# A change to a kernel

A Trainium2 kernel in Tile. Each change is traced through the code before it is run; then its result is given, and at the end why.

## The inputs

From the reference program:

~~~python
D_MODEL = 2048
BATCH = 1
SEQ = 256
DEPTH = 1
GRID_W = 64
PLE_DIM = 256
D_ATTN = D_MODEL // 2
D_CONV = D_MODEL - D_ATTN
N_HEADS = 8
HEAD_DIM = D_ATTN // N_HEADS
N_CONV_GROUPS = 8
CONV_W = 3
WIN_ROWS_MAX = 8
WIN_COLS = 16
D_FF = 5632
RMS_EPS = 1e-6
D_IN = 3 * D_ATTN + 3 * D_CONV
kernel_name = 'hybrid_natten_shortconv_macaron_block'
_first_inputs = setup_inputs
_narrow_inputs = setup_inputs
~~~

The reference program's inputs, by name, type and shape:

~~~text
x: float32 [1, 256, 2048]
p: float32 [1, 1, 256, 256]
ffn1_norm: float32 [1, 2048]
ffn1_wg: float32 [1, 2048, 5632]
ffn1_wu: float32 [1, 2048, 5632]
ffn1_wd: float32 [1, 5632, 2048]
mix_norm: float32 [1, 2048]
w_in: float32 [1, 2048, 6144]
rpb: float32 [1, 8, 15, 31]
conv_w: float32 [1, 3, 1024]
conv_b: float32 [1, 1024]
attn_out_norm: float32 [1, 1024]
conv_out_norm: float32 [1, 1024]
w_out: float32 [1, 2048, 2048]
ffn2_norm: float32 [1, 2048]
ffn2_wg: float32 [1, 2048, 5632]
ffn2_wu: float32 [1, 2048, 5632]
ffn2_wd: float32 [1, 5632, 2048]
ple_norm: float32 [1, 2048]
ple_w_gate: float32 [1, 2048, 2048]
ple_w_proj: float32 [1, 256, 2048]
final_norm: float32 [2048]
~~~

## The kernel

This version passes the check below. Parts that the changes do not touch are left out, as marked.

~~~python
from collections import deque
from contextlib import ExitStack
from functools import partial
import concourse.bass as bass
import concourse.tile as tile
from concourse import mybir
from concourse.masks import make_identity
from concourse._compat import with_exitstack
F32 = mybir.dt.float32
F32R = mybir.dt.float32r
BF16 = mybir.dt.bfloat16
AF = mybir.ActivationFunctionType
ALU = mybir.AluOpType
AX = mybir.AxisListType
PSUM = bass.MemoryType.PSUM
P = 128
D = 2048
DFF = 5632
KT = D // P
NC = D // 512
SEQ = 256
EPS = 1e-6
SCALE = 128.0 ** -0.5
NWARM = 9
COL = dict(ffn1=0, mix=16, ffn2=32, ple=48, attn=64, conv=72, cb=80, cw=88)
NCOL = 112
@with_exitstack
def block_kernel(ctx, tc, x, xT, pT, cols, fin, bias, mask,
                 wg1, ws1, wu1, wd1, win, wout, wg2, ws2, wu2, wd2, wpg, wpp, out):
    nc = tc.nc
    cpool = ctx.enter_context(tc.tile_pool(name="const", bufs=1))
    wpool = ctx.enter_context(tc.tile_pool(name="weights", bufs=1))
    work = ctx.enter_context(tc.tile_pool(name="work", bufs=2))
    small = ctx.enter_context(tc.tile_pool(name="small", bufs=4))
    psum = ctx.enter_context(tc.tile_pool(name="psum", bufs=2, space=PSUM))
    def act(out, in_, func=AF.Copy, **kw):
        nc.scalar.activation(out=out, in_=in_, func=func, **kw)
    stt = nc.vector.scalar_tensor_tensor
    tt = nc.vector.tensor_tensor
    def f(ap):
        return ap.bitcast(F32)
    col = cpool.tile([P, NCOL], F32, name="col")
    nc.sync.dma_start(out=col, in_=cols)
    ident = cpool.tile([P, P], F32, name="ident")
    make_identity(nc, ident)
    warm = cpool.tile([P, 1], F32, name="warm")
    nc.gpsimd.memset(warm, 1.0)
    act(warm, warm, AF.Silu)
    warm2 = work.tile([P, 512], BF16, tag="junk", name="warm2", bufs=1)
    nc.vector.memset(warm2, 0.0)
    wps = psum.tile([P, 512], F32, tag="tr", name="warm_ps")
    for i in range(NWARM):
        nc.tensor.matmul(wps, lhsT=warm2[:, 0:P], rhs=warm2, start=i == 0, stop=i == NWARM - 1)
    mhalf = cpool.tile([P, 8], F32, name="mhalf")
    nc.gpsimd.memset(mhalf, -0.5)
    h = [cpool.tile([P, D], F32, name=f"h{t}") for t in range(2)]
    aTh = [cpool.tile([P, 4, SEQ], F32R, name=f"aTh{c}") for c in range(4)]
    aTl = [cpool.tile([P, 4, SEQ], F32R, name=f"aTl{c}") for c in range(4)]
    banks = dict(wide=True, unit=0, tr=0)
    def tr_ps(name):
        banks["tr"] += 1
        tag = "pb" if banks["wide"] and banks["tr"] % 2 else "tr"
        return psum.tile([P, 512], F32, tag=tag, name=name)
    def unit_ps(name):
        banks["unit"] += 1
        tag = "pa" if banks["wide"] and banks["unit"] % 2 else "mm"
        return [psum.tile([P, 512], F32, tag=tag, name=f"{name}_{t}") for t in range(2)]
    def big(j, name):
        return (work.tile([P, 4, SEQ], F32R, tag=f"gh{j}", name=name + "h", bufs=1),
                work.tile([P, 4, SEQ], F32R, tag=f"gl{j}", name=name + "l", bufs=1))
    def wk(name):
        return work.tile([P, 512], F32, tag="wk", name=name, bufs=WK)
    WK = 10
    def raw_tile(name):
        return wpool.tile([P, 1024], F32, tag="raw", name=f"raw_{name}", bufs=8)
    def fetch(src, name):
        raw = raw_tile(name)
        nc.sync.dma_start(out=raw, in_=src)
        return raw
    def split(raw, name, parts=1):
        hi = wpool.tile([P, 1024], F32R, tag="whi", name=f"whi_{name}", bufs=5)
        lo = wpool.tile([P, 1024], F32R, tag="wlo", name=f"wlo_{name}", bufs=5)
        n = 1024 // parts
        for i in range(parts):
            sl = slice(i * n, (i + 1) * n)
            act(hi[:, sl], raw[:, sl])
            tt(out=lo[:, sl], in0=raw[:, sl], in1=f(hi[:, sl]), op=ALU.subtract)
        return hi, lo
    def mm3(ps, xh, xl, wh, wl, first, last):
        nc.tensor.matmul(ps, lhsT=xh, rhs=wh, start=first, stop=False)
        nc.tensor.matmul(ps, lhsT=xh, rhs=wl, start=False, stop=False)
        nc.tensor.matmul(ps, lhsT=xl, rhs=wh, start=False, stop=last)
    queue = deque()
    def pump(n=1):
        for _ in range(min(n, len(queue))):
            queue.popleft()()
    def pieces(w, n, name, lhs, flush_at=None, starting=False, hook=None, out=None):
        ps = unit_ps(name)
        if out is not None:
            out["pg"] = ps
        ng = 4 if flush_at is not None else len(lhs)
        for g in range(ng):
            if g == flush_at:
                pump(len(queue))
            if hook is not None:
                hook(g)
            xh, xl = lhs[g]
            for s in range(2):
                nm = f"{name}_{g}_{s}"
                src = w[n, g][:, s * 1024:(s + 1) * 1024]
                if starting:
                    raw = raw_tile(nm)
                    m = 1 if g == 0 else 2
                    for i in range(0, 2, m):
                        load_xT(g, 2 * s + i, m)
                        isl = slice(i * 512, (i + m) * 512)
                        nc.sync.dma_start(out=raw[:, isl], in_=src[:, isl])
                else:
                    raw = fetch(src, nm)
                hi, lo = split(raw, nm, 2 if starting else 1)
                for j in range(2):
                    k = s * 2 + j
                    kk = g * 4 + k
                    for t in range(2):
                        tsl = slice(t * P, (t + 1) * P)
                        mm3(ps[t], xh[:, k, tsl], xl[:, k, tsl],
                            hi[:, j * 512:(j + 1) * 512], lo[:, j * 512:(j + 1) * 512],
                            kk == 0, kk == ng * 4 - 1)
                pump()
                yield
        return ps
    def unit(*a, **kw):
        g = pieces(*a, **kw)
        while True:
            try:
                next(g)
            except StopIteration as e:
                return e.value
    aT = list(zip(aTh, aTl))
    def split_ps(ps, hi, lo):
        act(hi, ps)
        tt(out=lo, in0=ps, in1=f(hi), op=ALU.subtract)
    stats = {}
    nslot = {}
    def square_stat(which, i, t, o=None, n=512):
        if o is None:
            o = i * 512
        if (which, t) not in stats:
            stats[which, t] = small.tile([P, 5], F32, tag=f"ss{t}", name=f"ss_{which}_{t}", bufs=2)
            nslot[which, t] = 0
        nslot[which, t] += 1
        junk = work.tile([P, 512], F32, tag="junk", name=f"junk_{which}_{i}_{t}", bufs=1)
        act(junk[:, 0:n], h[t][:, o:o + n], AF.Square, accum_out=stats[which, t][:, i:i + 1])
    def rstd_of(which, only=None):
        nm = f"{which}_{only}"
        tsel = (0, 1) if only is None else (only,)
        n = len(tsel)
        s = small.tile([P, n], F32, tag="sm", name=f"sm_{nm}")
        for i, t in enumerate(tsel):
            nc.vector.tensor_reduce(out=s[:, i:i + 1], in_=stats[which, t][:, 0:nslot[which, t]],
                                    op=ALU.add, axis=AX.X)
        s2 = small.tile([P, n], F32, tag="sm2", name=f"sm2_{nm}")
        nc.vector.tensor_scalar(out=s2, in0=s, scalar1=1.0 / D, scalar2=EPS,
                                op0=ALU.mult, op1=ALU.add)
        r = small.tile([P, n], F32, tag="rstd", name=f"rstd_{nm}", bufs=4)
        nc.gpsimd.tensor_tensor(out=r, in0=s2, in1=mhalf[:, 0:n], op=ALU.pow)
        return r
    def next_aT(which, c, p):
        ps = tr_ps(f"trh_{which}_{c}_{p}")
        for kk in range(2):
            k = p * 2 + kk
            for t in range(2):
                nc.tensor.transpose(ps[:, kk * 256 + t * P:kk * 256 + (t + 1) * P],
                                    h[t][:, c * 512 + k * P:c * 512 + (k + 1) * P], ident)
        for kk in range(2):
            k = p * 2 + kk
            g = col[:, COL[which] + c * 4 + k:COL[which] + c * 4 + k + 1]
            act(aTh[c][:, k, :], ps[:, kk * 256:(kk + 1) * 256], scale=g)
            stt(out=aTl[c][:, k, :], in0=ps[:, kk * 256:(kk + 1) * 256], scalar=g,
                in1=f(aTh[c][:, k, :]), op0=ALU.mult, op1=ALU.subtract)
    def finish_chunk(which, c):
        for p in range(2):
            queue.append(partial(next_aT, which, c, p))
        if which == "ffn2" and c < 2:
            queue.append(partial(factors, which, c))
        for t in range(2):
            square_stat(which, c, t)
    xraw = {}
    def load_xT(c, k0, n):
        if c not in xraw:
            xraw[c] = work.tile([P, 4, SEQ], F32, tag="y", name=f"xT_{c}", bufs=2)
        raw = xraw[c]
        nc.sync.dma_start(out=raw[:, k0:k0 + n, :],
                          in_=xT[c].rearrange("p (k s) -> p k s", k=4)[:, k0:k0 + n, :])
        for k in range(k0, k0 + n):
            g = col[:, c * 4 + k:c * 4 + k + 1]
            act(aTh[c][:, k, :], raw[:, k, :], scale=g)
            stt(out=aTl[c][:, k, :], in0=raw[:, k, :], scalar=g, in1=f(aTh[c][:, k, :]),
                op0=ALU.mult, op1=ALU.subtract)
    def load_x(g):
        if g in (1, 2):
            t = g - 1
            nc.sync.dma_start(out=h[t], in_=x[t * P:(t + 1) * P, :])
            for c in range(4):
                square_stat("ffn1", c, t)
    def transpose_pair(z, p, name):
        ps = tr_ps(f"{name}_{p}")
        for kk in range(2):
            for t in range(2):
                nc.tensor.transpose(ps[:, kk * 256 + t * P:kk * 256 + (t + 1) * P],
                                    z[t][:, (p * 2 + kk) * P:(p * 2 + kk + 1) * P], ident)
        return ps.rearrange("p (k s) -> p k s", k=2)
    def pair_major(z, p, name, dst):
        hi, lo = dst
        tp = transpose_pair(z, p, name)
        split_ps(tp, hi[:, 2 * p:2 * p + 2, :], lo[:, 2 * p:2 * p + 2, :])
    SF = []
    homes = dict(ffn1=("v", "g2", "g3", "y"), ffn2=("v", "y", "g2", "g3"))
    pairs = dict(v=("vh", "vl"), y=("y", "y"), g2=("gh2", "gl2"), g3=("gh3", "gl3"))
    def factors(nm, c, raw=None):
        if c == 0:
            del SF[:]
        tags = pairs[homes[nm][c]]
        sh, sl = [work.tile([P, 4, 2, P], F32R, tag=tags[i], name=f"{nm}s{'hl'[i]}{c}",
                            bufs=2 if tags[i] == "y" else 1) for i in range(2)]
        SF.append((sh, sl))
        a = raw_tile(f"{nm}sa{c}")
        if raw is None:
            tt(out=a, in0=f(aTh[c].rearrange("p k s -> p (k s)")),
               in1=f(aTl[c].rearrange("p k s -> p (k s)")), op=ALU.add)
        else:
            for k in range(4):
                act(a[:, k * SEQ:(k + 1) * SEQ], raw[:, k, :],
                    scale=col[:, c * 4 + k:c * 4 + k + 1])
        a = a.rearrange("p (k e t s) -> p k e t s", k=2, e=2, t=2)
        v = raw_tile(f"{nm}sv{c}").rearrange("p (i k s) -> p i k s", i=4, k=2)
        tt(out=v[:, 0], in0=a[:, :, 0, 1], in1=a[:, :, 1, 1], op=ALU.subtract)
        tt(out=v[:, 2], in0=a[:, :, 0, 1], in1=a[:, :, 0, 0], op=ALU.subtract)
        tt(out=v[:, 1], in0=a[:, :, 1, 1], in1=v[:, 2], op=ALU.subtract)
        tt(out=v[:, 3], in0=a[:, :, 1, 0], in1=v[:, 1], op=ALU.subtract)
        act(sh, v)
        tt(out=sl, in0=v, in1=f(sh), op=ALU.subtract)
    def aux(i, k):
        c, j = k // 2, k % 2
        return SF[c][0][:, i - 1, j, :], SF[c][1][:, i - 1, j, :]
    def quad(r, o, k):
        c, j = k // 2, (k % 2) * 2 + o
        return aTh[c][:, j, r * P:(r + 1) * P], aTl[c][:, j, r * P:(r + 1) * P]
    class Pair:
        def __init__(self, nm, w, i, rstd):
            self.nm, self.w, self.i, self.rstd = f"{nm}s{i}", w, i, rstd
        def mm(self, q, x, w, k):
            xh, xl = x
            mm3(self.q[q], xh, xl, w[0], w[1], k == 0, k == 7)
        def step(self, n):
            if n < 8:
                if n == 0:
                    self.q = {q: psum.tile([P, 512], F32, tag=tag, name=f"{self.nm}q{q}")
                              for q, tag in ((7, "pa"), (2, "pa"), (6, "pb"), (4, "pb"))}
                r = [fetch(self.w[self.i, n, h_], f"{self.nm}_{n}_{h_}") for h_ in range(2)]
                b12, b21, b11, b22 = [r[h_][:, j * 512:(j + 1) * 512]
                                      for h_ in range(2) for j in range(2)]
                tt(out=b12, in0=b12, in1=b22, op=ALU.add)
                tt(out=b11, in0=b12, in1=b11, op=ALU.add)
                tt(out=b22, in0=b11, in1=b21, op=ALU.add)
                u = [split(r[h_], f"{self.nm}_{n}_{h_}") for h_ in range(2)]
                for q, x, h_, j in ((7, aux(3, n), 0, 0), (2, quad(0, 1, n), 0, 1),
                                    (6, aux(2, n), 1, 0), (4, quad(1, 1, n), 1, 1)):
                    self.mm(q, x, [z[:, j * 512:(j + 1) * 512] for z in u[h_]], n)
                return
            if n == 8:
                self.q = {q: psum.tile([P, 512], F32, tag=tag, name=f"{self.nm}q{q}")
                          for q, tag in ((1, "pa"), (5, "pa"), (3, "pb"))}
            k0 = 2 * (n - 8)
            rs = [fetch(self.w[self.i, k0, 1], f"{self.nm}_{n}_0")]
            t1 = raw_tile(f"{self.nm}_{n}_t")
            nc.sync.dma_start(out=t1.rearrange("p (k c) -> p k c", k=2),
                              in_=self.w[self.i, k0:k0 + 2, 0, :, 0:512].rearrange("k p c -> p k c"))
            rs.append(fetch(self.w[self.i, k0 + 1, 1], f"{self.nm}_{n}_1"))
            us = []
            for d in range(2):
                us.append(split(rs[d], f"{self.nm}_{n}_{d}"))
                sl = slice(d * 512, (d + 1) * 512)
                tt(out=t1[:, sl], in0=t1[:, sl], in1=rs[d][:, 0:512], op=ALU.add)
            us.append(split(t1, f"{self.nm}_{n}_t"))
            for d in range(2):
                u = [[z[:, j * 512:(j + 1) * 512] for z in us[d]] for j in range(2)]
                self.mm(1, quad(0, 0, k0 + d), u[0], k0 + d)
                self.mm(3, aux(4, k0 + d), u[1], k0 + d)
            for d in range(2):
                self.mm(5, aux(1, k0 + d), [z[:, d * 512:(d + 1) * 512] for z in us[2]], k0 + d)
        def half(self):
            q = self.q
            self.c = [wk(f"{self.nm}c{i}") for i in range(4)]
            c11, c12, c21, c22 = self.c
            act(c12, q[6])
            act(c11, q[2])
            tt(out=c22, in0=q[7], in1=c12, op=ALU.add)
            tt(out=c21, in0=q[4], in1=c22, op=ALU.subtract)
        def whole(self):
            q = self.q
            c11, c12, c21, c22 = self.c
            x = wk(f"{self.nm}x")
            act(x, q[1])
            tt(out=c11, in0=c11, in1=x, op=ALU.add)
            tt(out=c21, in0=c21, in1=x, op=ALU.add)
            tt(out=x, in0=q[5], in1=x, op=ALU.subtract)
            tt(out=c22, in0=c22, in1=x, op=ALU.add)
            tt(out=c12, in0=c12, in1=x, op=ALU.add)
            tt(out=c12, in0=q[3], in1=c12, op=ALU.add)
            for i, z in enumerate(self.c):
                act(z, z, AF.Silu, scale=self.rstd[:, i // 2:i // 2 + 1])
    def swiglu(nm, nxt, wg, ws, wu, wd, first):
        pend = []
        gate = {}
        def combine(u, pr, sched):
            banks["wide"] = pr is None
            if pr is None:
                while pend:
                    pend.pop()()
                for _ in u:
                    pass
                return
            for n, cnt in enumerate(sched):
                for i in range(cnt):
                    next(u, None)
                    while pend:
                        pend.pop()()
                pr.step(n)
                if n == 7:
                    pend.append(pr.half)
                if n == 11:
                    pend.append(pr.whole)
            for _ in u:
                assert False
        def up(fc, g, j):
            pu = yield from pieces(wu, fc, f"{nm}u{fc}", aT,
                                   hook=load_x if first and fc == 0 else None)
            if fc == 0:
                gate["rstd"] = rstd_of(nm)
                for t in range(2):
                    act(g[t], gate["pg"][t], AF.Silu, scale=gate["rstd"][:, t:t + 1])
            for t in range(2):
                stt(out=g[t], in0=pu[t], scalar=gate["rstd"][:, t:t + 1], in1=g[t],
                    op0=ALU.mult, op1=ALU.mult)
            dst = big(j, f"{nm}g{fc}")
            for p in range(2):
                queue.append(partial(pair_major, g, p, f"{nm}gT{fc}", dst))
            return dst
        def down(c0, gs, last):
            for c in range(4):
                po = yield from pieces(wd[:, c0:c0 + len(gs)], c, f"{nm}d{c0}_{c}", gs)
                for t in range(2):
                    hs = h[t][:, c * 512:(c + 1) * 512]
                    stt(out=hs, in0=po[t], scalar=0.5, in1=hs, op0=ALU.mult, op1=ALU.add)
                if last:
                    finish_chunk(nxt, c)
        def opening():
            if not first:
                gate["pg"] = yield from pieces(wg, 0, f"{nm}g0", aT)
            g = [wk(f"{nm}sg0_{t}") for t in range(2)]
            dst = yield from up(0, g, 0)
            yield
            pump(len(queue))
            yield
            yield from down(0, [dst], False)
        def period(i, pr):
            gs = []
            for j in range(2):
                gs.append((yield from up(1 + 2 * i + j, [pr.c[j], pr.c[2 + j]], j)))
            yield from down(1 + 2 * i, gs, i == 4)
        if first:
            banks["wide"] = True
            for n, _ in enumerate(pieces(wg, 0, f"{nm}g0", aT, starting=True, out=gate)):
                if n % 2:
                    factors(nm, n // 2, xraw[n // 2])
            sched = [2, 2, 1, 1, 1, 1, 1, 1, 2, 2, 2, 2]
        else:
            queue.append(partial(factors, nm, 2))
            queue.append(partial(factors, nm, 3))
            sched = [4, 3, 2, 3, 2, 2, 1, 1, 2, 2, 2, 2]
        pr = Pair(nm, ws, 0, None)
        combine(opening(), pr, sched)
        pr.rstd = gate["rstd"]
        for i in range(5):
            nx = Pair(nm, ws, i + 1, gate["rstd"]) if i < 4 else None
            combine(period(i, pr), nx, [2] * 8 + [4] * 4)
            pr = nx
        banks["wide"] = True
    swiglu("ffn1", "mix", wg1, ws1, wu1, wd1, True)
    rstd = rstd_of("mix")
    def evict_scaled(ps, name):
        z = []
        for t in range(2):
            zt = wk(f"{name}_{t}")
            act(zt, ps[t], scale=rstd[:, t:t + 1])
            z.append(zt)
        return z
    def group_norm(y, gcol, j, slot, name):
        yn = [None, None]
        def normalise(t):
            ps = tr_ps(f"yt_{name}_{t}")
            ss = small.tile([P, 4], F32, tag="gs", name=f"gs_{name}_{t}")
            for g in range(4):
                gsl = slice(g * P, (g + 1) * P)
                nc.tensor.transpose(ps[:, gsl], y[:, g, t * P:(t + 1) * P], ident)
            junk = work.tile([P, 512], F32, tag="junk", name=f"gj_{name}_{t}", bufs=1)
            for g in range(4):
                gsl = slice(g * P, (g + 1) * P)
                act(junk[:, gsl], ps[:, gsl], AF.Square, accum_out=ss[:, g:g + 1])
            s2 = small.tile([P, 4], F32, tag="gs2", name=f"gs2_{name}_{t}")
            nc.vector.tensor_scalar(out=s2, in0=ss, scalar1=1.0 / 128, scalar2=EPS,
                                    op0=ALU.mult, op1=ALU.add)
            r = small.tile([P, 4], F32, tag="gr", name=f"gr_{name}_{t}")
            nc.gpsimd.tensor_tensor(out=r, in0=s2, in1=mhalf[:, 0:4], op=ALU.pow)
            yn[t] = wk(f"yn_{name}_{t}")
            tt(out=yn[t].rearrange("p (g c) -> p g c", g=4),
               in0=ps.rearrange("p (g c) -> p g c", g=4),
               in1=r.unsqueeze(2).broadcast_to([P, 4, P]), op=ALU.mult)
        def gained(p):
            if p == 0:
                mixed[slot] = big(j, f"m_{name}")
            mh, ml = mixed[slot]
            tp = transpose_pair(yn, p, f"yn_{name}")
            for i in range(2):
                k = p * 2 + i
                g = col[:, gcol + k:gcol + k + 1]
                act(mh[:, k, :], tp[:, i, :], scale=g)
                stt(out=ml[:, k, :], in0=tp[:, i, :], scalar=g, in1=f(mh[:, k, :]),
                    op0=ALU.mult, op1=ALU.subtract)
        def both():
            normalise(0)
            normalise(1)
        return [both, lambda: None, partial(gained, 0), partial(gained, 1)]
    msk = cpool.tile([P, 64], F32, name="msk")
    nc.sync.dma_start(out=msk, in_=mask)
    mixed = [None] * 4
    def head_major(z, j, name, dst):
        def step(p):
            if p == 0:
                dst.append(big(j, name))
            pair_major(z, p, f"{name}T", dst[0])
        queue.append(partial(step, 0))
        queue.append(partial(step, 1))
    def attention(c):
# ... lines 446 to 451 left out
        y = work.tile([P, 4, SEQ], F32, tag="y", name=f"ya{c}", bufs=2)
        def scores(pr, t):
            nm = f"{c}_{pr}_{t}"
            (qh, ql), (kh, kl) = qd[0], kd[0]
            bm = work.tile([P, 512], F32, tag="bm", name=f"bm_{nm}", bufs=2)
# ... lines 457 to 469 left out
            mx = small.tile([P, 2], F32, tag="mx", name=f"mx_{nm}")
            nc.vector.tensor_reduce(out=mx, in_=s.rearrange("p (a b) -> p a b", a=2),
                                    op=ALU.max, axis=AX.X, negate=True)
            z = small.tile([P, 2], F32, tag="z", name=f"z_{nm}")
# ... lines 474 to 476 left out
            rz = small.tile([P, 2], F32, tag="rz", name=f"rz_{nm}")
# ... lines 478 to 482 left out
        def probT(hd):
            pr, i = hd // 2, hd % 2
            ps = tr_ps(f"pT_{c}_{hd}")
            for kt in range(2):
                for t in range(2):
                    nc.tensor.transpose(ps[:, kt * 256 + t * P:kt * 256 + (t + 1) * P],
                                        prob[pr, t][:, i * 256 + kt * P:i * 256 + (kt + 1) * P],
                                        ident)
            ph = work.tile([P, 512], F32R, tag="ph", name=f"ph_{c}_{hd}", bufs=2)
            pl = work.tile([P, 512], F32R, tag="pl", name=f"pl_{c}_{hd}", bufs=2)
            split_ps(ps, ph, pl)
            phl[hd] = ph, pl
# ... lines 495 to 507 left out
        queue.extend(partial(scores, pr, t) for pr in range(2) for t in range(2))
        pv = unit(win, 4 + c, f"v{c}", aT)
        vh = work.tile([P, 2, 512], F32R, tag="vh", name=f"vh{c}", bufs=1)
        vl = work.tile([P, 2, 512], F32R, tag="vl", name=f"vl{c}", bufs=1)
# ... lines 512 to 521 left out
    def conv(c):
        zc = evict_scaled(unit(win, 8 + c, f"c{c}", aT), f"c{c}")
        pu = unit(win, 10 + c, f"u{c}", aT)
# ... lines 525 to 527 left out
        y = work.tile([P, 4, SEQ], F32, tag="y", name=f"yc{c}", bufs=2)
        def w(j, g):
            o = COL["cw"] + j * 8 + c * 4 + g
            return col[:, o:o + 1]
        def taps(p):
            tp = transpose_pair(zc, p, f"cu{c}")
            for i in range(2):
                g = p * 2 + i
                act(y[:, g, :], tp[:, i, :], AF.Identity, scale=w(1, g),
                    bias=col[:, COL["cb"] + c * 4 + g:COL["cb"] + c * 4 + g + 1])
                stt(out=y[:, g, 1:], in0=tp[:, i, 0:SEQ - 1], scalar=w(0, g), in1=y[:, g, 1:],
                    op0=ALU.mult, op1=ALU.add)
                stt(out=y[:, g, 0:SEQ - 1], in0=tp[:, i, 1:], scalar=w(2, g),
                    in1=y[:, g, 0:SEQ - 1], op0=ALU.mult, op1=ALU.add)
        def gate(p):
            tp = transpose_pair(zb, p, f"zb{c}")
            tt(out=y[:, 2 * p:2 * p + 2, :], in0=tp, in1=y[:, 2 * p:2 * p + 2, :], op=ALU.mult)
        queue.extend(partial(taps, p) for p in range(2))
# ... lines 546 to 553 left out
        po = unit(wout, c, f"o{c}", mixed, flush_at=3 if c == 0 else 4)
# ... lines 555 to 559 left out
    rstd = rstd_of("ple")
    praw = wk("praw").rearrange("p (k s) -> p k s", k=2)
    nc.sync.dma_start(out=praw, in_=pT.rearrange("p (k s) -> p k s", k=2))
    pTh = work.tile([P, 512], F32R, tag="ph", name="pTh", bufs=2).rearrange("p (k s) -> p k s", k=2)
    pTl = work.tile([P, 512], F32R, tag="pl", name="pTl", bufs=2).rearrange("p (k s) -> p k s", k=2)
    act(pTh, praw)
    tt(out=pTl, in0=praw, in1=f(pTh), op=ALU.subtract)
    gfin = [work.tile([P, 1024], F32, tag=f"gl{i}", name=f"gfin{i}", bufs=1) for i in range(2)]
    for i in range(2):
        nc.sync.dma_start(out=gfin[i], in_=fin[i].broadcast_to([P, 1024]))
    hgt = [work.tile([P, 1024], F32, tag=f"gh{i}", name=f"hg{i}", bufs=1) for i in range(4)]
    hg = [[hgt[t * 2 + c // 2][:, (c % 2) * 512:(c % 2 + 1) * 512] for c in range(4)]
          for t in range(2)]
    def ple_sig(t, i, n, pgate):
        s = wk(f"sig{i}_{t}")[:, 0:n]
        act(s, pgate, AF.Sigmoid, scale=rstd[:, t:t + 1])
        return s
    def ple_add(t, i, o, n, s, proj):
        tt(out=s, in0=s, in1=proj, op=ALU.mult)
        hs = h[t][:, o:o + n]
        tt(out=hs, in0=hs, in1=s, op=ALU.add)
        square_stat("fin", i, t, o, n)
    for c in range(4):
        hi, lo = split(fetch(wpp[c // 2][:, (c % 2) * 1024:(c % 2 + 1) * 1024], f"ppr{c}"), f"pp{c}")
# ... lines 584 to 589 left out
        pr = []
# ... lines 591 to 601 left out
    pg = unit_ps("pg3")
    pgb = tr_ps("pg3_b")
    late = []
    for g in range(4):
        xh, xl = aT[g]
# ... lines 607 to 626 left out
    for a, b, c_, d, kk in late:
        mm3(pg[0], a[:, 0:P], b[:, 0:P], c_, d, False, kk == 15)
    for o, dst in ((0, pg[1]), (256, pgb)):
        for a, b, c_, d, kk in late:
            mm3(dst[:, 0:256], a[:, P:], b[:, P:], c_[:, o:o + 256], d[:, o:o + 256],
                False, kk == 15)
    def finish(t):
        r = rstd_of("fin", t)
        for c in range(3):
            if c == 1:
                nc.vector.tensor_scalar_mul(hg[t][c], hg[t][c], r)
            else:
                act(hg[t][c], hg[t][c], scale=r)
            nc.sync.dma_start(out=out[t * P:(t + 1) * P, c * 512:(c + 1) * 512], in_=hg[t][c])
        stt(out=hg[t][3], in0=h[t][:, 1536:], scalar=r, in1=gfin[1][:, 512:],
            op0=ALU.mult, op1=ALU.mult)
        nc.sync.dma_start(out=out[t * P:(t + 1) * P, 1536:], in_=hg[t][3])
    ple_add(0, 3, 1536, 512, ple_sig(0, 3, 512, pg[0]), pr[0])
    sa = ple_sig(1, 3, 256, pg[1][:, 0:256])
# ... lines 646 to 650 left out
def kernel(x, p, ffn1_norm, ffn1_wg, ffn1_wu, ffn1_wd, mix_norm, w_in, rpb, conv_w, conv_b,
# ... lines 652 to 656 left out
    def tiles(w):
        w = np.asarray(w)[0]
        k, n = w.shape
        return np.ascontiguousarray(
            w.reshape(k // 512, 4, P, n // 512, 512).transpose(3, 0, 2, 1, 4)
        ).reshape(n // 512, k // 512, P, 2048)
    def quads(w):
        w = np.asarray(w)[0][:, 512:]
        return np.ascontiguousarray(
            w.reshape(8, 2, P, 5, 2, 512)[:, (0, 1, 0, 1), :, :, (1, 0, 0, 1)]
            .reshape(2, 2, 8, P, 5, 512).transpose(4, 2, 0, 3, 1, 5)).reshape(5, 8, 2, P, 1024)
    def kmajor(a):
        a = np.asarray(a)
        c = a.shape[1] // 512
        return np.ascontiguousarray(
            a.T.reshape(c, 4, P, SEQ).transpose(0, 2, 1, 3)).reshape(c, P, 4 * SEQ)
    def colv(v):
        return np.asarray(v).reshape(-1, P).T
# ... lines 675 to 688 left out
    st = np.clip(c64 - 8, 0, 48)
# ... lines 690 to 709 left out
    args = [nc.dram_tensor(f"in_{n}", a.shape, mybir.dt.from_np(a.dtype),
                           kind="ExternalInput").ap() for n, a in arrays.items()]
    args.append(nc.dram_tensor("out_0", (SEQ, D), F32, kind="ExternalOutput").ap())
# ... lines 713 to 717 left out
~~~

## The check

Each version is built for the chip and then run in the instruction-level simulator with its race detector on. The run must end, and the outputs must be finite and agree with the reference within bounds. A version can fail by a data race, a semaphore race, a deadlock, NaN or inf, wrong values, a read of memory that it has not written, or a refusal by the build. The simulator fills memory that was never written with NaN and refuses most reads of bytes that still belong to an earlier tile. Tile gives a tile its slot at its first write; tiles of one tag take their slots in the order in which the code first writes them, while other ready work may be reordered; a deadlock over slots is found when the kernel is built.

## Change 1, to the kernel above

~~~diff
--- before.py
+++ after.py
@@ -61,9 +61,9 @@
         banks["tr"] += 1
         tag = "pb" if banks["wide"] and banks["tr"] % 2 else "tr"
         return psum.tile([P, 512], F32, tag=tag, name=name)
-    def unit_ps(name):
+    def unit_ps(name, wide=True):
         banks["unit"] += 1
-        tag = "pa" if banks["wide"] and banks["unit"] % 2 else "mm"
+        tag = "pa" if wide and banks["unit"] % 2 else "mm"
         return [psum.tile([P, 512], F32, tag=tag, name=f"{name}_{t}") for t in range(2)]
     def big(j, name):
         return (work.tile([P, 4, SEQ], F32R, tag=f"gh{j}", name=name + "h", bufs=1),
@@ -71,15 +71,16 @@
     def wk(name):
         return work.tile([P, 512], F32, tag="wk", name=name, bufs=WK)
     WK = 10
+    HELD = 6
     def raw_tile(name):
-        return wpool.tile([P, 1024], F32, tag="raw", name=f"raw_{name}", bufs=8)
+        return wpool.tile([P, 1024], F32, tag="raw", name=f"raw_{name}", bufs=6)
     def fetch(src, name):
         raw = raw_tile(name)
         nc.sync.dma_start(out=raw, in_=src)
         return raw
     def split(raw, name, parts=1):
-        hi = wpool.tile([P, 1024], F32R, tag="whi", name=f"whi_{name}", bufs=5)
-        lo = wpool.tile([P, 1024], F32R, tag="wlo", name=f"wlo_{name}", bufs=5)
+        hi = wpool.tile([P, 1024], F32R, tag="whi", name=f"whi_{name}", bufs=HELD)
+        lo = wpool.tile([P, 1024], F32R, tag="wlo", name=f"wlo_{name}", bufs=HELD)
         n = 1024 // parts
         for i in range(parts):
             sl = slice(i * n, (i + 1) * n)
@@ -94,48 +95,74 @@
     def pump(n=1):
         for _ in range(min(n, len(queue))):
             queue.popleft()()
-    def pieces(w, n, name, lhs, flush_at=None, starting=False, hook=None, out=None):
+    def products(ps, x, k, w, kk, last):
+        for j in range(2):
+            for t in range(2):
+                tsl = slice(t * P, (t + 1) * P)
+                mm3(ps[t], x[0][:, k + j, tsl], x[1][:, k + j, tsl],
+                    w[0][:, j * 512:(j + 1) * 512], w[1][:, j * 512:(j + 1) * 512],
+                    kk + j == 0, kk + j == last)
+    def unit(w, n, name, lhs, flush_at=None):
         ps = unit_ps(name)
-        if out is not None:
-            out["pg"] = ps
-        ng = 4 if flush_at is not None else len(lhs)
+        ng = len(lhs)
         for g in range(ng):
             if g == flush_at:
                 pump(len(queue))
-            if hook is not None:
-                hook(g)
-            xh, xl = lhs[g]
             for s in range(2):
                 nm = f"{name}_{g}_{s}"
-                src = w[n, g][:, s * 1024:(s + 1) * 1024]
-                if starting:
-                    raw = raw_tile(nm)
-                    m = 1 if g == 0 else 2
-                    for i in range(0, 2, m):
-                        load_xT(g, 2 * s + i, m)
-                        isl = slice(i * 512, (i + m) * 512)
-                        nc.sync.dma_start(out=raw[:, isl], in_=src[:, isl])
-                else:
-                    raw = fetch(src, nm)
-                hi, lo = split(raw, nm, 2 if starting else 1)
-                for j in range(2):
-                    k = s * 2 + j
-                    kk = g * 4 + k
-                    for t in range(2):
-                        tsl = slice(t * P, (t + 1) * P)
-                        mm3(ps[t], xh[:, k, tsl], xl[:, k, tsl],
-                            hi[:, j * 512:(j + 1) * 512], lo[:, j * 512:(j + 1) * 512],
-                            kk == 0, kk == ng * 4 - 1)
+                wt = split(fetch(w[n, g][:, s * 1024:(s + 1) * 1024], nm), nm)
+                products(ps, lhs[g], 2 * s, wt, g * 4 + 2 * s, ng * 4 - 1)
                 pump()
-                yield
         return ps
-    def unit(*a, **kw):
-        g = pieces(*a, **kw)
-        while True:
-            try:
-                next(g)
-            except StopIteration as e:
-                return e.value
+    def unit_items(w, n, name, lhs, done, wide=False, early=None, late=None):
+        st = {}
+        ng = len(lhs)
+        def prep(g, s):
+            nm = f"{name}_{g}_{s}"
+            src = w[n, g][:, s * 1024:(s + 1) * 1024]
+            if early is not None:
+                out = early(g, s, nm, src)
+            else:
+                out = split(fetch(src, nm), nm)
+            if late is not None:
+                late(g, s)
+            return out
+        def run(g, s, wt):
+            if "ps" not in st:
+                banks["wide"] = wide
+                st["ps"] = unit_ps(name, wide)
+            products(st["ps"], lhs[g], 2 * s, wt, g * 4 + 2 * s, ng * 4 - 1)
+            if g == ng - 1 and s == 1:
+                done(st["ps"])
+            pump()
+        for g in range(ng):
+            for s in range(2):
+                yield 1, partial(prep, g, s), partial(run, g, s)
+    def drive(items):
+        bb = nc.cur_bb.bb
+        first = len(bb.instructions)
+        held = 0
+        todo = deque()
+        def run_one():
+            cost, data, run = todo.popleft()
+            run(data)
+            return cost
+        for cost, prep, run in items:
+            while held + cost > HELD:
+                held -= run_one()
+            todo.append((cost, prep() if prep is not None else None, run))
+            held += cost
+        while todo:
+            run_one()
+        prev = {}
+        for ins in list(bb.instructions)[first:]:
+            e = ins.engine
+            if not str(e).endswith('SP'): continue
+            if e in prev:
+                tc.add_manual_dep(ins, prev[e], mybir.DependencyInfo(
+                    mybir.DependencyClass.NoSync, mybir.DependencyReason.DATA),
+                    reason="program order")
+            prev[e] = ins.name
     aT = list(zip(aTh, aTl))
     def split_ps(ps, hi, lo):
         act(hi, ps)
@@ -182,7 +209,8 @@
         for p in range(2):
             queue.append(partial(next_aT, which, c, p))
         if which == "ffn2" and c < 2:
-            queue.append(partial(factors, which, c))
+            for p in range(2):
+                queue.append(partial(factors, which, c, p))
         for t in range(2):
             square_stat(which, c, t)
     xraw = {}
@@ -217,29 +245,31 @@
     SF = []
     homes = dict(ffn1=("v", "g2", "g3", "y"), ffn2=("v", "y", "g2", "g3"))
     pairs = dict(v=("vh", "vl"), y=("y", "y"), g2=("gh2", "gl2"), g3=("gh3", "gl3"))
-    def factors(nm, c, raw=None):
-        if c == 0:
+    def factors(nm, c, p, raw=None):
+        if c == 0 and p == 0:
             del SF[:]
-        tags = pairs[homes[nm][c]]
-        sh, sl = [work.tile([P, 4, 2, P], F32R, tag=tags[i], name=f"{nm}s{'hl'[i]}{c}",
-                            bufs=2 if tags[i] == "y" else 1) for i in range(2)]
-        SF.append((sh, sl))
-        a = raw_tile(f"{nm}sa{c}")
+        if p == 0:
+            tags = pairs[homes[nm][c]]
+            SF.append([work.tile([P, 4, 2, P], F32R, tag=tags[i], name=f"{nm}s{'hl'[i]}{c}",
+                                 bufs=2 if tags[i] == "y" else 1) for i in range(2)])
+        sh, sl = SF[c]
+        a = wk(f"{nm}sa{c}_{p}")
+        k = 2 * p
         if raw is None:
-            tt(out=a, in0=f(aTh[c].rearrange("p k s -> p (k s)")),
-               in1=f(aTl[c].rearrange("p k s -> p (k s)")), op=ALU.add)
+            tt(out=a, in0=f(aTh[c][:, k:k + 2, :].rearrange("p k s -> p (k s)")),
+               in1=f(aTl[c][:, k:k + 2, :].rearrange("p k s -> p (k s)")), op=ALU.add)
         else:
-            for k in range(4):
-                act(a[:, k * SEQ:(k + 1) * SEQ], raw[:, k, :],
-                    scale=col[:, c * 4 + k:c * 4 + k + 1])
-        a = a.rearrange("p (k e t s) -> p k e t s", k=2, e=2, t=2)
-        v = raw_tile(f"{nm}sv{c}").rearrange("p (i k s) -> p i k s", i=4, k=2)
-        tt(out=v[:, 0], in0=a[:, :, 0, 1], in1=a[:, :, 1, 1], op=ALU.subtract)
-        tt(out=v[:, 2], in0=a[:, :, 0, 1], in1=a[:, :, 0, 0], op=ALU.subtract)
-        tt(out=v[:, 1], in0=a[:, :, 1, 1], in1=v[:, 2], op=ALU.subtract)
-        tt(out=v[:, 3], in0=a[:, :, 1, 0], in1=v[:, 1], op=ALU.subtract)
-        act(sh, v)
-        tt(out=sl, in0=v, in1=f(sh), op=ALU.subtract)
+            for i in range(2):
+                act(a[:, i * SEQ:(i + 1) * SEQ], raw[:, k + i, :],
+                    scale=col[:, c * 4 + k + i:c * 4 + k + i + 1])
+        a11, a21, a12, a22 = [a[:, i * P:(i + 1) * P] for i in range(4)]
+        v = wk(f"{nm}sv{c}_{p}").rearrange("p (i s) -> p i s", i=4)
+        tt(out=v[:, 0], in0=a21, in1=a22, op=ALU.subtract)
+        tt(out=v[:, 2], in0=a21, in1=a11, op=ALU.subtract)
+        tt(out=v[:, 1], in0=a22, in1=v[:, 2], op=ALU.subtract)
+        tt(out=v[:, 3], in0=a12, in1=v[:, 1], op=ALU.subtract)
+        act(sh[:, :, p], v)
+        tt(out=sl[:, :, p], in0=v, in1=f(sh[:, :, p]), op=ALU.subtract)
     def aux(i, k):
         c, j = k // 2, k % 2
         return SF[c][0][:, i - 1, j, :], SF[c][1][:, i - 1, j, :]
@@ -247,48 +277,57 @@
         c, j = k // 2, (k % 2) * 2 + o
         return aTh[c][:, j, r * P:(r + 1) * P], aTl[c][:, j, r * P:(r + 1) * P]
     class Pair:
-        def __init__(self, nm, w, i, rstd):
-            self.nm, self.w, self.i, self.rstd = f"{nm}s{i}", w, i, rstd
+        def __init__(self, nm, w, i, gate):
+            self.nm, self.w, self.i, self.gate = f"{nm}s{i}", w, i, gate
         def mm(self, q, x, w, k):
             xh, xl = x
             mm3(self.q[q], xh, xl, w[0], w[1], k == 0, k == 7)
-        def step(self, n):
+        def prep(self, n):
+            nm = f"{self.nm}_{n}"
+            w = self.w[self.i]
             if n < 8:
-                if n == 0:
-                    self.q = {q: psum.tile([P, 512], F32, tag=tag, name=f"{self.nm}q{q}")
-                              for q, tag in ((7, "pa"), (2, "pa"), (6, "pb"), (4, "pb"))}
-                r = [fetch(self.w[self.i, n, h_], f"{self.nm}_{n}_{h_}") for h_ in range(2)]
+                r = [fetch(w[n, h_], f"{nm}_{h_}") for h_ in range(2)]
                 b12, b21, b11, b22 = [r[h_][:, j * 512:(j + 1) * 512]
                                       for h_ in range(2) for j in range(2)]
                 tt(out=b12, in0=b12, in1=b22, op=ALU.add)
                 tt(out=b11, in0=b12, in1=b11, op=ALU.add)
                 tt(out=b22, in0=b11, in1=b21, op=ALU.add)
-                u = [split(r[h_], f"{self.nm}_{n}_{h_}") for h_ in range(2)]
+                return [split(r[h_], f"{nm}_{h_}") for h_ in range(2)]
+            k0 = 2 * (n - 8)
+            rs = [fetch(w[k0, 1], f"{nm}_0"), fetch(w[k0 + 1, 1], f"{nm}_1")]
+            t1 = raw_tile(f"{nm}_t")
+            nc.sync.dma_start(out=t1.rearrange("p (k c) -> p k c", k=2),
+                              in_=w[k0:k0 + 2, 0, :, 0:512].rearrange("k p c -> p k c"))
+            us = [split(rs[d], f"{nm}_{d}") for d in range(2)]
+            for d in range(2):
+                sl = slice(d * 512, (d + 1) * 512)
+                tt(out=t1[:, sl], in0=t1[:, sl], in1=rs[d][:, 0:512], op=ALU.add)
+            return us + [split(t1, f"{nm}_t")]
+        def run(self, n, us):
+            if n in (0, 8):
+                self.q = {q: psum.tile([P, 512], F32, tag=tag, name=f"{self.nm}q{q}")
+                          for q, tag in (((7, "pa"), (2, "pa"), (6, "pb"), (4, "pb")) if n == 0
+                                         else ((1, "pa"), (5, "pa"), (3, "pb")))}
+            def col_of(u, j):
+                return [z[:, j * 512:(j + 1) * 512] for z in u]
+            if n < 8:
                 for q, x, h_, j in ((7, aux(3, n), 0, 0), (2, quad(0, 1, n), 0, 1),
                                     (6, aux(2, n), 1, 0), (4, quad(1, 1, n), 1, 1)):
-                    self.mm(q, x, [z[:, j * 512:(j + 1) * 512] for z in u[h_]], n)
+                    self.mm(q, x, col_of(us[h_], j), n)
+                if n == 7:
+                    self.half()
                 return
-            if n == 8:
-                self.q = {q: psum.tile([P, 512], F32, tag=tag, name=f"{self.nm}q{q}")
-                          for q, tag in ((1, "pa"), (5, "pa"), (3, "pb"))}
             k0 = 2 * (n - 8)
-            rs = [fetch(self.w[self.i, k0, 1], f"{self.nm}_{n}_0")]
-            t1 = raw_tile(f"{self.nm}_{n}_t")
-            nc.sync.dma_start(out=t1.rearrange("p (k c) -> p k c", k=2),
-                              in_=self.w[self.i, k0:k0 + 2, 0, :, 0:512].rearrange("k p c -> p k c"))
-            rs.append(fetch(self.w[self.i, k0 + 1, 1], f"{self.nm}_{n}_1"))
-            us = []
             for d in range(2):
-                us.append(split(rs[d], f"{self.nm}_{n}_{d}"))
-                sl = slice(d * 512, (d + 1) * 512)
-                tt(out=t1[:, sl], in0=t1[:, sl], in1=rs[d][:, 0:512], op=ALU.add)
-            us.append(split(t1, f"{self.nm}_{n}_t"))
+                self.mm(1, quad(0, 0, k0 + d), col_of(us[d], 0), k0 + d)
+                self.mm(3, aux(4, k0 + d), col_of(us[d], 1), k0 + d)
             for d in range(2):
-                u = [[z[:, j * 512:(j + 1) * 512] for z in us[d]] for j in range(2)]
-                self.mm(1, quad(0, 0, k0 + d), u[0], k0 + d)
-                self.mm(3, aux(4, k0 + d), u[1], k0 + d)
-            for d in range(2):
-                self.mm(5, aux(1, k0 + d), [z[:, d * 512:(d + 1) * 512] for z in us[2]], k0 + d)
+                self.mm(5, aux(1, k0 + d), col_of(us[2], d), k0 + d)
+            if n == 11:
+                self.whole()
+        def items(self):
+            for n in range(12):
+                yield 2 if n < 8 else 3, partial(self.prep, n), partial(self.run, n)
         def half(self):
             q = self.q
             self.c = [wk(f"{self.nm}c{i}") for i in range(4)]
@@ -308,84 +347,109 @@
             tt(out=c22, in0=c22, in1=x, op=ALU.add)
             tt(out=c12, in0=c12, in1=x, op=ALU.add)
             tt(out=c12, in0=q[3], in1=c12, op=ALU.add)
-            for i, z in enumerate(self.c):
-                act(z, z, AF.Silu, scale=self.rstd[:, i // 2:i // 2 + 1])
+            def silu(t):
+                for z in self.c[2 * t:2 * t + 2]:
+                    act(z, z, AF.Silu, scale=self.gate["rstd"][:, t:t + 1])
+            for t in range(2):
+                queue.append(partial(silu, t))
     def swiglu(nm, nxt, wg, ws, wu, wd, first):
-        pend = []
         gate = {}
-        def combine(u, pr, sched):
-            banks["wide"] = pr is None
-            if pr is None:
-                while pend:
-                    pend.pop()()
-                for _ in u:
-                    pass
-                return
-            for n, cnt in enumerate(sched):
-                for i in range(cnt):
-                    next(u, None)
-                    while pend:
-                        pend.pop()()
-                pr.step(n)
-                if n == 7:
-                    pend.append(pr.half)
-                if n == 11:
-                    pend.append(pr.whole)
-            for _ in u:
-                assert False
-        def up(fc, g, j):
-            pu = yield from pieces(wu, fc, f"{nm}u{fc}", aT,
-                                   hook=load_x if first and fc == 0 else None)
-            if fc == 0:
-                gate["rstd"] = rstd_of(nm)
+        g0 = [wk(f"{nm}sg0_{t}") for t in range(2)]
+        def merge(u, pr, sched):
+            s_items = pr.items()
+            for cnt in sched:
+                for _ in range(cnt):
+                    yield next(u)
+                yield next(s_items)
+            assert next(u, None) is None
+        def gate0(early=None, late=None):
+            def done(ps):
+                gate["pg"] = ps
+                if not first:
+                    silu0()
+            return unit_items(wg, 0, f"{nm}g0", aT, done, wide=first, early=early, late=late)
+        def silu0():
+            gate["rstd"] = rstd_of(nm)
+            for t in range(2):
+                act(g0[t], gate["pg"][t], AF.Silu, scale=gate["rstd"][:, t:t + 1])
+        def up(fc, g, dst, wide=False, late=None):
+            def done(pu):
+                if first and fc == 0:
+                    silu0()
+                gs = g()
                 for t in range(2):
-                    act(g[t], gate["pg"][t], AF.Silu, scale=gate["rstd"][:, t:t + 1])
-            for t in range(2):
-                stt(out=g[t], in0=pu[t], scalar=gate["rstd"][:, t:t + 1], in1=g[t],
-                    op0=ALU.mult, op1=ALU.mult)
-            dst = big(j, f"{nm}g{fc}")
-            for p in range(2):
-                queue.append(partial(pair_major, g, p, f"{nm}gT{fc}", dst))
-            return dst
-        def down(c0, gs, last):
+                    stt(out=gs[t], in0=pu[t], scalar=gate["rstd"][:, t:t + 1], in1=gs[t],
+                        op0=ALU.mult, op1=ALU.mult)
+                dst.append(big(fc - 1 & 1, f"{nm}g{fc}"))
+                for p in range(2):
+                    queue.append(partial(pair_major, gs, p, f"{nm}gT{fc}", dst[-1]))
+            return unit_items(wu, fc, f"{nm}u{fc}", aT, done, wide=wide, late=late)
+        class Lazy:
+            def __init__(self, sets, n):
+                self.sets, self.n = sets, n
+            def __len__(self):
+                return self.n
+            def __getitem__(self, i):
+                return self.sets[i]
+        def down(c0, n, sets, last, wide=False):
             for c in range(4):
-                po = yield from pieces(wd[:, c0:c0 + len(gs)], c, f"{nm}d{c0}_{c}", gs)
-                for t in range(2):
-                    hs = h[t][:, c * 512:(c + 1) * 512]
-                    stt(out=hs, in0=po[t], scalar=0.5, in1=hs, op0=ALU.mult, op1=ALU.add)
-                if last:
-                    finish_chunk(nxt, c)
+                def done(po, c=c):
+                    for t in range(2):
+                        hs = h[t][:, c * 512:(c + 1) * 512]
+                        stt(out=hs, in0=po[t], scalar=0.5, in1=hs, op0=ALU.mult, op1=ALU.add)
+                    if last:
+                        finish_chunk(nxt, c)
+                yield from unit_items(wd[:, c0:c0 + n], c, f"{nm}d{c0}_{c}", Lazy(sets, n), done,
+                                      wide=wide)
+        def nothing(fn=None):
+            return 0, None, lambda _: fn() if fn is not None else None
         def opening():
-            if not first:
-                gate["pg"] = yield from pieces(wg, 0, f"{nm}g0", aT)
-            g = [wk(f"{nm}sg0_{t}") for t in range(2)]
-            dst = yield from up(0, g, 0)
-            yield
-            pump(len(queue))
-            yield
-            yield from down(0, [dst], False)
-        def period(i, pr):
-            gs = []
+            sets = []
+            if first:
+                def late(g, s):
+                    load_x(g) if s == 0 else None
+                    if g == 0:
+                        factors(nm, 3, s, xraw[3])
+                yield from up(0, lambda: g0, sets, late=late)
+            else:
+                yield from gate0()
+                yield from up(0, lambda: g0, sets)
+            yield nothing()
+            yield nothing(lambda: pump(len(queue)))
+            yield from down(0, 1, sets, False)
+        def period(i, pr, wide=False):
+            sets = []
             for j in range(2):
-                gs.append((yield from up(1 + 2 * i + j, [pr.c[j], pr.c[2 + j]], j)))
-            yield from down(1 + 2 * i, gs, i == 4)
-        if first:
-            banks["wide"] = True
-            for n, _ in enumerate(pieces(wg, 0, f"{nm}g0", aT, starting=True, out=gate)):
-                if n % 2:
-                    factors(nm, n // 2, xraw[n // 2])
-            sched = [2, 2, 1, 1, 1, 1, 1, 1, 2, 2, 2, 2]
-        else:
-            queue.append(partial(factors, nm, 2))
-            queue.append(partial(factors, nm, 3))
-            sched = [4, 3, 2, 3, 2, 2, 1, 1, 2, 2, 2, 2]
-        pr = Pair(nm, ws, 0, None)
-        combine(opening(), pr, sched)
-        pr.rstd = gate["rstd"]
-        for i in range(5):
-            nx = Pair(nm, ws, i + 1, gate["rstd"]) if i < 4 else None
-            combine(period(i, pr), nx, [2] * 8 + [4] * 4)
-            pr = nx
+                yield from up(1 + 2 * i + j, lambda j=j: [pr.c[j], pr.c[2 + j]], sets, wide)
+            yield from down(1 + 2 * i, 2, sets, i == 4, wide)
+        def early(g, s, nm_, src):
+            raw = raw_tile(nm_)
+            m = 1 if g == 0 else 2
+            for i in range(0, 2, m):
+                load_xT(g, 2 * s + i, m)
+                isl = slice(i * 512, (i + m) * 512)
+                nc.sync.dma_start(out=raw[:, isl], in_=src[:, isl])
+            out = split(raw, nm_, 2)
+            if g > 0:
+                factors(nm, g - 1, s, xraw[g - 1])
+            return out
+        def everything():
+            if first:
+                yield from gate0(early)
+                sched = [2, 2, 1, 1, 1, 1, 1, 1, 2, 2, 2, 2]
+            else:
+                for c in (2, 3):
+                    for p in range(2):
+                        queue.append(partial(factors, nm, c, p))
+                sched = [4, 3, 2, 3, 2, 2, 1, 1, 2, 2, 2, 2]
+            pr = Pair(nm, ws, 0, gate)
+            yield from merge(opening(), pr, sched)
+            for i in range(4):
+                nx = Pair(nm, ws, i + 1, gate)
+                yield from merge(period(i, pr), nx, [2] * 8 + [4] * 4)
+                pr = nx
+            yield from period(4, pr, True)
+        drive(everything())
         banks["wide"] = True
     swiglu("ffn1", "mix", wg1, ws1, wu1, wd1, True)
     rstd = rstd_of("mix")
~~~

### Trace

1. The hunks in order.
   - `unit_ps` takes `wide` as an argument (PSUM tags "pa"/"mm").
   - "raw" goes from 8 to 6 slots; "whi" and "wlo" go from 5 to 6.
   - `pieces` becomes `products`, `unit`, `unit_items` and `drive`, which prepares weights ahead of their matmuls and chains SP instructions.
   - `finish_chunk` queues two half factors.
   - `factors` works per pair `p`, with scratch from "wk" instead of "raw".
   - `Pair` is split into `prep`, `run` and `items`; its Silu calls go to `queue`.
   - `swiglu` becomes a generator of (cost, prep, run) with `merge`, `Lazy`, `nothing` and `early`/`late`.

2. Space. A raw, whi or wlo tile is 1024 × 4 = 4096 bytes per partition. Two raw slots leave (8192) and one whi plus one wlo arrive (8192). "wk" stays at 10 slots, so growth is zero.

3. Trip counts. `next(u)` inside `merge` would raise if a schedule were too long, and the assert would fire if it were too short. ffn1 opening: up 8 + two `nothing` + down 4×2 = 18; schedule 2+2+6×1+4×2 = 18. ffn2 adds gate0's 8 for 26; schedule 4+3+2+3+2+2+1+1+8 = 26. Period: 16 + 4×4 = 32; schedule 8×2+4×4 = 32. All match.

4. Weight slots. `while held + cost > HELD: held -= run_one()` keeps at most 6 prepared sets. A `Pair` prep costs 2 or 3, matching its `split` calls; a unit costs 1; `nothing` costs 0. By hand: six gate0 preps fill 6, then the seventh first runs item 0. With a held cost of 6 and a `Pair` prep of 3, at least three are released first. No whi tile waits on a reader that needs its own prep. Raw tiles are read only inside the prep that makes them, at most 3 of 6.

5. Arithmetic of `products`. For g=0, s=0, j=0 start is `0 == 0`; for g=3, s=1, j=1 it is 12+2+1 = 15 against `ng * 4 - 1` = 15, last. For a one-set down the end is 3. The x index is 2s+j, as before. `mixed` has length 4, so `ng=len(lhs)` agrees, and `lhs[g]` is read after the flush.

6. `factors` halves. The old view (k e t s) puts e=0,t=0 in block 0; e=0,t=1 in 1; e=1,t=0 in 2; e=1,t=1 in 3. The names a11, a21, a12, a22 are blocks 0..3. v0 = a21−a22, v2 = a21−a11, v1 = a22−v2, v3 = a12−v1: the old formulas. `sh[:, :, p]` is [P,4,128], like `v`. `aux` reads j = k%2 = p, so both halves are written under the names read.

7. Tag "y", 2 slots, in ffn1. Write order: xT_0, xT_1, xT_2, xT_3, then sh3, sl3. xT_2 is first written in early(2,0), after factors(0,1) in early(1,1) released xT_0. xT_3 follows factors(1,1) in early(2,1). sh3 takes the slot of xT_2, released by factors(2,1). Can sl3 get a slot? xT_3 is still read by factors(3,1), which the code writes after sl3's first write. Those reads are `act(a[...], raw[:, k + i, :])` into a fresh wk tile. They need neither sl3 nor anything computed from it, and few of the 10 wk slots are live. Other ready work may pass the blocked subtract, so xT_3 is released and sl3 proceeds. No cycle.

8. Tag "pa" at the start. gate0 has `banks["unit"]` = 1 and wide, so it takes both pa slots. P0's q7 and q2 need them, yet `silu0` comes in the done of up(0), seven or more items on. Does P0 block what `silu0` needs? It needs stats from `load_x(1)` and `load_x(2)`, now issued in `late` after the fetches of u2 and u4. SP order is fixed, so u4's fetch must be able to go: it needs a raw slot, and raws ahead of it drain because P0 and P1 hold 4 whi sets and u2, u3 make 6 at most. So h[1] arrives, the squares run, `silu0` runs with no need of up's matmuls, and pa frees. The old code, too, had a pa wait on later-written Silu work; here the chain is shown acyclic on its own.

9. Direction of `tc.add_manual_dep(ins, prev[e], ...)`. A reversed edge would make a cycle with the data order. The signature is from_inst, to_inst.name, and the related helper adds an edge to the earlier instruction from the later ones, so from is the dependent. `ins` after `prev[e]` is program order. The edge needs no semaphore; completion waits still come from the tiles. The Trainium skill's page on DMA says two DMAs on one queue are not ordered in completion, but nothing here uses this edge for data.

10. Queue contents. ffn2 starts with at most two `next_aT` of chunk 3, seen from the printed lines, then four half factors. Runs 0 and 1 take the former, 2 to 5 the factors. gate0 reads aT[3] at run 6. P4 needs chunk 2 after 14 unit items; P6 needs chunk 3 later still. In ffn1, factors(3,·) are in the preps of u0 and u1. Part of attention and conv is left out, so their own wk use is not judged.

11. Late lookups. The `Pair` Silus are queued at n=11 and popped by items 0 and 1 of the next period; `done` of up reads `pr.c` at item 7. `gate["rstd"]` is set by u7, before P11. In down, sets[1] is appended at item 15 and transposed by the pumps at 15 and 16; its first reader is item 18. The opening flushes in its second `nothing` before down. t0 keeps c[0:2] and t1 c[2:4].

12. `big(fc - 1 & 1, ...)` parses as (fc−1)&1: fc=0 gives 1, fc=1 gives 0, fc=2 gives 1. fc=0's readers in opening's down precede fc=2's writes in code. The factor homes are gh2, gh3, v and y, so none clashes.

13. wk in a period: 4 for `pr.c`, 4 for the next half, 1 for x, 9 of 10. PSUM: half reads q7, q2, q6, q4 before n=8 takes pa and pb again; the last period goes wide only after `whole`. Its parity picks pa or mm, each pair read by `done` before that tag comes again. Four tags of two banks make 8.

14. Weighing. No race arises, since every dependency goes through tiles, and no operand changes engine or memory kind. The riskiest new access is sl3's first write while xT_3 is still held; it is closed by `act(a[:, i * SEQ:(i + 1) * SEQ], raw[:, k + i, :], ...)`, which can proceed alone. Next comes the SP chain beside the pa wait, closed in step 8. The forecast is a pass, with a slot deadlock as the remaining risk.

Verdict before the run: it passes the check (chance of passing: 77 in 100).

### Result

The version passed the check.

## Why change 1 passed

A near version deadlocked:

~~~text
DeadlockException: Deadlock detected!
Tile bm_0_1_0_6458 (needed by I-6459, InstDMACopy from kernel.py::520) is waiting for a slot of tag 'bm' of pool 'work' (bufs=2); all of that tag's slots are held by bm_0_0_0_6380, bm_0_0_1_6419.
Tile ffn1s0q7_494 (needed by I-498, InstMatmult from kernel.py::91) is waiting for a slot of tag 'pa' of pool 'psum' (bufs=2); all of that tag's slots are held by ffn1g0_0_235, ffn1g0_1_236.
[cut]
~~~

From that version to this one:

~~~diff
--- before.py
+++ after.py
@@ -158,4 +158,5 @@
         for ins in list(bb.instructions)[first:]:
             e = ins.engine
+            if not str(e).endswith('SP'): continue
             if e in prev:
                 tc.add_manual_dep(ins, prev[e], mybir.DependencyInfo(
~~~

It could most easily have broken in `drive`. gate0 holds both "pa" banks until `silu0`, but `Pair.run(0)` wants them for q7 and q2 ten items before u7's `done` calls `silu0`. The Silu needs statistics of h[1], loaded in u4's prep.

The near version differs only in lacking `if not str(e).endswith('SP'): continue`, so it chained every engine in written order. Its message shows `ffn1s0q7_494` waiting for "pa", held by `ffn1g0_0_235` and `ffn1g0_1_236`.

The rest of the cycle is likely, since the message is cut. P0 (2), u2, u3 and P1 (2) fill the six "whi" slots, so u4's split waits on ACT. The squares of h[1] stand behind that split, and the matmuls that would free a slot stand behind q7 on PE. The "bm" wait is likely a consequence.

With the `continue`, only SP is chained. Matmuls of u2 and u3 into "mm" may pass the blocked q7, and the squares may pass a blocked split. u4's fetch and the h[1] load need only raw slots. The gate's Silu then frees "pa". The deciding rule is from the checker's description and the two runs: tiles of one tag take their slots in the order in which the code first writes them, while Tile may reorder other ready work unless a manual edge forbids it.

On a chip. No chip run of this version is shown, and a pass in the simulator leaves that open.

The trace in hindsight. The forecast was right. Step 8 decided it: it found the "pa" wait and followed the SP chain to u4 and h[1], with a count of six sets that holds on recount. It never says that the squares and the Silu may pass u4's blocked split on ACT, or that u2's and u3's matmuls may pass q7 on PE. That freedom is exactly what the near version removed. Step 9 read the edge direction from the signature; the pass settles that doubt, since a reversed SP edge would have opposed the written order. The pass also settles the "y" wait of step 7. Step 10 touches code partly left out and rests on printed lines only.

To carry over. When a change chains instructions of an engine in written order, list each tile that waits for a slot whose release is written later, and check that nothing needed for that release stands behind the waiter on a chained engine.
